# A change to a kernel

A Trainium2 kernel in Tile. Each change is traced through the code before it is run; then its result is given, and at the end why.

## The inputs

From the reference program:

~~~python
D_MODEL = 2048
BATCH = 1
SEQ = 512
DEPTH = 1
CHUNK = 64
N_MIXERS = 4
N_CONV_LAYERS = len(range(0, DEPTH, N_MIXERS))
N_POOL_LAYERS = len(range(1, DEPTH, N_MIXERS))
N_ATT_LAYERS = len(range(2, DEPTH, N_MIXERS))
N_SSM_LAYERS = len(range(3, DEPTH, N_MIXERS))
D_FF = 4 * D_MODEL
CONV_WIDTH = 3
POOL_WINDOWS = (2, 4, 8, 16)
N_POOL_GROUPS = len(POOL_WINDOWS)
POOL_GROUP = D_MODEL // N_POOL_GROUPS
ATT_HEAD_DIM = 128
ATT_HEADS = D_MODEL // ATT_HEAD_DIM
ATT_LEFT_CHUNKS = 8
ATT_PAD = ATT_LEFT_CHUNKS * CHUNK
ATT_BAND = ATT_PAD + CHUNK
REL_CLIP = 256
MASK_VALUE = -1e30
SSM_GROUP = 16
SSM_GROUPS = D_MODEL // SSM_GROUP
SSM_STATE = 64
SSM_BLOCK = 16
SSM_N_BLOCKS = SSM_GROUPS // SSM_BLOCK
DT_MIN = 1e-3
DT_MAX = 1e-1
RMS_EPS = 1e-6
kernel_name = 'interleaved_hybrid_streaming_encoder'
_drawn_inputs = setup_inputs
def setup_inputs(seed: int = 0) -> dict:
    key = jax.random.key(seed)
    ks = jax.random.split(key, 32)
    f32 = jnp.float32
    def nrm(k, shape, scale):
        return jax.random.normal(k, shape, f32) * scale
    nA, nB, nC, nD = N_CONV_LAYERS, N_POOL_LAYERS, N_ATT_LAYERS, N_SSM_LAYERS
    G, N = SSM_GROUPS, SSM_STATE
    inv_d = D_MODEL ** -0.5
    return {
        'x': nrm(ks[0], (BATCH, SEQ, D_MODEL), 1.0),
        'norm_mix': 1.0 + nrm(ks[1], (DEPTH, D_MODEL), 0.02),
        'norm_mlp': 1.0 + nrm(ks[2], (DEPTH, D_MODEL), 0.02),
        'mlp_w1': nrm(ks[3], (DEPTH, D_MODEL, D_FF), inv_d),
        'mlp_w2': nrm(ks[4], (DEPTH, D_FF, D_MODEL), D_FF ** -0.5),
        'conv_w_in': nrm(ks[5], (nA, D_MODEL, 3 * D_MODEL), inv_d),
        'conv_w': nrm(ks[6], (nA, CONV_WIDTH, D_MODEL), CONV_WIDTH ** -0.5),
        'conv_w_out': nrm(ks[7], (nA, D_MODEL, D_MODEL), inv_d),
        'pool_w_in': nrm(ks[8], (nB, D_MODEL, D_MODEL), inv_d),
        'pool_w_group': nrm(ks[9], (nB, N_POOL_GROUPS, POOL_GROUP, POOL_GROUP), POOL_GROUP ** -0.5),
        'pool_scale': 1.0 + nrm(ks[10], (nB, D_MODEL), 0.1),
        'att_w_qkv': nrm(ks[11], (nC, D_MODEL, 3 * D_MODEL), inv_d),
        'att_q_norm': 1.0 + nrm(ks[12], (nC, ATT_HEAD_DIM), 0.02),
        'att_k_norm': 1.0 + nrm(ks[13], (nC, ATT_HEAD_DIM), 0.02),
        'att_rel_bias': nrm(ks[14], (nC, ATT_HEADS, 2 * REL_CLIP + 1), 0.5),
        'att_w_out': nrm(ks[15], (nC, D_MODEL, D_MODEL), inv_d),
        'ssm_a_re': -0.5 + nrm(ks[16], (nD, G, N), 0.01),
        'ssm_a_im': math.pi * jnp.arange(N, dtype=f32) + nrm(ks[17], (nD, G, N), 0.01),
        'ssm_log_dt': jax.random.uniform(ks[18], (nD, G), f32, math.log(DT_MIN), math.log(DT_MAX)),
        'ssm_b_re': nrm(ks[19], (nD, G, N, SSM_GROUP), (2 * SSM_GROUP) ** -0.5),
        'ssm_b_im': nrm(ks[20], (nD, G, N, SSM_GROUP), (2 * SSM_GROUP) ** -0.5),
        'ssm_c_re': nrm(ks[21], (nD, G, SSM_GROUP, N), (2 * N) ** -0.5 * 4.0),
        'ssm_c_im': nrm(ks[22], (nD, G, SSM_GROUP, N), (2 * N) ** -0.5 * 4.0),
        'ssm_d': nrm(ks[23], (nD, D_MODEL), 1.0),
        'ssm_w_glu': nrm(ks[24], (nD, D_MODEL, 2 * D_MODEL), inv_d),
    }
def setup_inputs(seed=0):
    import zlib
    import numpy as np
    out = dict(_drawn_inputs(seed))
    spreads = {}
    factors = {'norm_mlp': 3.657}
    for name, (base, spread) in spreads.items():
        noise = np.random.default_rng([zlib.crc32(name.encode()), seed]).standard_normal(out[name].shape)
        drawn = base * np.exp(spread * noise) if base else spread * noise
        out[name] = __import__('jax').numpy.asarray(drawn.astype(out[name].dtype))
    for name, factor in factors.items():
        out[name] = (out[name] * factor).astype(out[name].dtype)
    return out
~~~

## The kernel

This version passes the check below.

~~~python
from contextlib import ExitStack
import concourse.bass as bass
import concourse.tile as tile
from concourse import mybir
from concourse.masks import make_identity
from concourse._compat import with_exitstack
F32 = mybir.dt.float32
F32R = mybir.dt.float32r
AF = mybir.ActivationFunctionType
ALU = mybir.AluOpType
P = 128
D = 2048
S = 512
DFF = 8192
KT = D // P
NP = KT // 2
HS = S // 2
GC = 256
XC = 512
NG = D // GC
NCH = DFF // D
QK = 4
WARM = 22
RING = 3
LEAD = 2
RMS_EPS = 1e-6
Y11, T1, T2, Y22, T3, Y21, T4, Y12 = range(8)
PLACE = {Y11: 0, Y12: 1, Y21: 2, Y22: 3, T1: 4, T2: 5, T3: 6, T4: 7}
HOME = {Y11: 0, Y12: 1, T1: 1, Y21: 2, Y22: 3}
X11, S1, S2, S4, S3, X12, X22 = range(7)
@with_exitstack
def trunk_kernel(
    ctx: ExitStack,
    tc: tile.TileContext,
    x: bass.AP,
    norm_mix: bass.AP,
    norm_mlp: bass.AP,
    mlp_w1: bass.AP,
    mlp_w2: bass.AP,
    conv_w_in: bass.AP,
    conv_w: bass.AP,
    conv_w_out: bass.AP,
    out: bass.AP,
):
    nc = tc.nc
    x, out = x[0], out[0]
    w_in, w_out = conv_w_in[0], conv_w_out[0]
    w1, w2 = mlp_w1[0], mlp_w2[0]
    act, dve, pe = nc.scalar, nc.vector, nc.tensor
    dram = ctx.enter_context(tc.tile_pool(name="dram", bufs=1, space=bass.MemoryType.DRAM))
    cst = ctx.enter_context(tc.tile_pool(name="cst", bufs=1))
    wp = ctx.enter_context(tc.tile_pool(name="wp", bufs=2))
    psum = ctx.enter_context(tc.tile_pool(name="psum", bufs=8, space=bass.MemoryType.PSUM))
    x_res = dram.tile([NG, P, 2 * S], F32, name="x_res")
    x_mid = [dram.tile([NG, P, 2 * S], F32, name=f"x_mid{i}") for i in range(NCH)]
    gated = dram.tile([NP, P, 8, HS], F32, name="gated")
    normed = dram.tile([NP, P, 8, HS], F32, name="normed")
    hidden = [dram.tile([NP, P, 8, HS], F32, name=f"hidden{i}") for i in range(NCH)]
    ident = cst.tile([P, P], F32, name="ident")
    ones = cst.tile([P, P], F32, name="ones")
    par = cst.tile([P, P], F32, name="par")
    rbc = cst.tile([P, S], F32, name="rbc")
    ssq = cst.tile([P, S], F32, name="ssq")
    cst.tile([P, 80], F32, name="ahead")
    quart = [cst.tile([P, 4, NP, HS], F32R, name=f"q_{n}") for n in ("hi", "lo")]
    sums = [cst.tile([P, 2, NP, HS], F32R, name=f"t_{n}") for n in ("hi", "lo")]
    cst.tile([P, 16], F32, name="behind")
    last_sum = [cst.tile([P, NP, HS], F32R, name=f"u_{n}") for n in ("hi", "lo")]
    def form(i):
        if i == T3:
            return last_sum
        return [quart[n][:, HOME[i]] if i in HOME else sums[n][:, i == T4] for n in range(2)]
    def gain(which, kt):
        return par[:, which * KT + kt : which * KT + kt + 1]
    def tap(i, kt):
        return par[:, (2 + i) * KT + kt : (2 + i) * KT + kt + 1]
    def split(hi, lo, src):
        act.copy(hi, src)
        dve.tensor_tensor(out=lo, in0=src, in1=hi.bitcast(F32), op=ALU.subtract)
    def bank():
        return psum.tile([P, S], F32, tag="acc", name="acc")
    def token_factors(tile):
        total = bank()
        pe.matmul(total, ones, ssq, start=True, stop=True)
        m, t = tile("m"), tile("t")
        dve.tensor_scalar(m, total, 1.0 / D, RMS_EPS, op0=ALU.mult, op1=ALU.add)
        act.activation(t, m, AF.Sqrt)
        dve.reciprocal(rbc, t)
        dve.tensor_tensor(out=t, in0=rbc, in1=rbc, op=ALU.mult)
        dve.tensor_tensor(out=t, in0=t, in1=m, op=ALU.mult)
        dve.tensor_scalar(t, t, -0.5, 1.5, op0=ALU.mult, op1=ALU.add)
        dve.tensor_tensor(out=rbc, in0=rbc, in1=t, op=ALU.mult)
    def load(w, r0, c0):
        r = wp.tile([P, KT, GC], F32, tag="r", name="r")
        for k in range(0, KT, QK):
            src = w[r0 + k * P : r0 + (k + QK) * P, c0 : c0 + GC]
            nc.sync.dma_start(r[:, k : k + QK, :], src.rearrange("(k p) c -> p k c", p=P))
        return r
    def operand(src, shape):
        hi = wp.tile(shape, F32R, tag="whi", name="whi", bufs=RING)
        lo = wp.tile(shape, F32R, tag="wlo", name="wlo", bufs=RING)
        split(hi, lo, src)
        return hi, lo
    def plain_operand(r, k0):
        return operand(r[:, k0 : k0 + QK, :], [P, QK, GC])
    def plain_products(acc, w, k0, k_first):
        hi, lo = w
        js, ks = range(2), range(QK)
        for j, k in [(j, k) for k in ks for j in js] if k_first else [(j, k) for j in js for k in ks]:
            cs, kt = slice(j * P, (j + 1) * P), k0 + k
            a, b = (quart[i][:, kt % 2 * 2 : kt % 2 * 2 + 2, kt // 2, :] for i in range(2))
            pe.matmul(acc[j], hi[:, k, cs], a, start=kt == 0, stop=False)
            pe.matmul(acc[j], hi[:, k, cs], b, start=False, stop=False)
            pe.matmul(acc[j], lo[:, k, cs], a, start=False, stop=kt == KT - 1)
    def quarters(r):
        v = r.rearrange("p (k h) c -> p k h c", h=2)
        x11, x12, x21, x22 = v[:, :, 0, :P], v[:, :, 1, :P], v[:, :, 0, P:], v[:, :, 1, P:]
        shape = [P, NP, P]
        s_a = wp.tile(shape, F32, tag="s", name="s")
        s_b = wp.tile(shape, F32, tag="s", name="s")
        def tt(o, a, b, op=ALU.subtract):
            dve.tensor_tensor(out=o, in0=a, in1=b, op=op)
        add = {
            S1: lambda: tt(s_a, x21, x22, ALU.add),
            S2: lambda: tt(s_b, s_a, x11),
            S4: lambda: tt(s_a, x12, s_b),
            S3: lambda: tt(x21, x11, x21),
        }
        src = {X11: x11, S1: s_a, S2: s_b, S4: s_a, S3: x21, X12: x12, X22: x22}
        return add, {i: lambda t=t: operand(t, shape) for i, t in src.items()}
    def differences(q):
        def tt(o, a, b):
            dve.tensor_tensor(out=q[:, o, :], in0=q[:, a, :], in1=q[:, b, :], op=ALU.subtract)
        tt(slice(4, 8, 2), slice(1, 4, 2), slice(0, 2))
        tt(5, 3, 4)
        tt(7, 2, 5)
    steps = []
    between = {}
    def at(i, fn, *args):
        between.setdefault(i, []).append((fn, args))
    loads = []
    def new_block(w, r0, c0, n):
        box = {"start": len(steps), "end": len(steps) + n}
        at(loads[-2]["end"] - LEAD - 1 if len(loads) > 1 else -1, lambda: box.update(r=load(w, r0, c0)))
        loads.append(box)
        return box
    def tile_c(box):
        box["c"] = mw.tile([P, 2, S], F32, tag="c", name="c")
        return box["c"]
    def plain(w, r0, c0):
        box = new_block(w, r0, c0, KT // QK)
        def multiply(op, k0):
            if k0 == 0:
                box["acc"] = [bank() for _ in range(2)]
            plain_products(box["acc"], op, k0, k_first=True)
        def out(k0):
            if k0 == KT - QK:
                c = tile_c(box)
                for j in range(2):
                    act.copy(c[:, j, :], box["acc"][j])
        for k0 in range(0, KT, QK):
            steps.append((
                lambda: None,
                lambda k0=k0: plain_operand(box["r"], k0),
                lambda op, k0=k0: multiply(op, k0),
                lambda k0=k0: out(k0),
            ))
        return box
    def fast(w, r0, c0, late=False):
        box = new_block(w, r0, c0, 7)
        t0, t1 = slice(0, HS), slice(HS, S)
        def add(i):
            if "made" not in box:
                box["made"] = quarters(box["r"])
            if late and i in (S1, S2):
                if i == S2:
                    box["made"][0][S1]()
                    box["made"][0][S2]()
            else:
                box["made"][0].get(i, lambda: None)()
        def multiply(op, i):
            if i == X11:
                bx, by, bz = (bank()[:, :HS] for _ in range(3))
                box["acc"] = {X11: bx, S1: bz, S2: bx, S4: bz, S3: bx, X12: by, X22: bx}
            acc = box["acc"][i]
            hi, lo = op
            f_hi, f_lo = form(i)
            for k in range(NP):
                first, last = k == 0 and i in (X11, S1, X12), k == NP - 1
                pe.matmul(acc, hi[:, k, :], f_hi[:, k, :], start=first, stop=False, skip_group_check=True)
                pe.matmul(acc, hi[:, k, :], f_lo[:, k, :], start=False, stop=False, skip_group_check=True)
                pe.matmul(acc, lo[:, k, :], f_hi[:, k, :], start=False, stop=last, skip_group_check=True)
        def out(i):
            acc = box["acc"][i]
            c = tile_c(box) if i == X11 else box["c"]
            o = {
                X11: c[:, 0, t0], S1: c[:, 1, t1], S2: c[:, 0, t1], S4: c[:, 0, t1],
                S3: c[:, 1, t1], X12: c[:, 0, t0], X22: c[:, 1, t0],
            }[i]
            if i in (S4, S3, X12):
                dve.tensor_tensor(out=o, in0=acc, in1=o, op=ALU.add)
            else:
                act.copy(o, acc)
        for i in (X11, X12, S2, S1, S3, S4, X22) if late else range(7):
            steps.append((
                lambda i=i: add(i),
                lambda i=i: box["made"][1][i](),
                lambda op, i=i: multiply(op, i),
                lambda i=i: out(i),
            ))
        return box
    def tile_q(name):
        return mw.tile([P, 8, HS], F32, tag="q", name=name, bufs=3)
    def tile_x(name="xt"):
        return mw.tile([P, 2, 16 + S], F32, tag="xt", name=name)
    def fetch(box, src, i):
        box[i] = tile_q("f")
        nc.sync.dma_start(box[i], src[:, :, PLACE[i], :].rearrange("k p t -> p k t"))
    def settle(box, i):
        split(*form(i), box.pop(i))
    def fetch_pairs(box, src, k, n):
        box[k] = tile_q("f")
        for i in range(n):
            nc.sync.dma_start(box[k][:, 4 * i : 4 * i + 4, :], src[k + i, :, :4, :])
    def settle_pairs(box, k, n):
        f = box.pop(k).rearrange("p (k q) t -> p q k t", q=4)[:, :, :n, :]
        split(*(quart[i][:, :, k : k + n, :] for i in range(2)), f)
    def settle_last(box):
        split(*(quart[i][:, :, NP - 1, :] for i in range(2)), box["q"][:, :4, :])
    def pass_over(last, first, src):
        s, f, box = last["start"], first["start"], {}
        at(s - 2, fetch_pairs, box, src, 0, 2)
        at(s, fetch_pairs, box, src, 2, 2)
        at(s + 1, settle_pairs, box, 0, 2)
        at(s + 1, fetch_pairs, box, src, 4, 2)
        at(s + 2, settle_pairs, box, 2, 2)
        at(s + 3, settle_pairs, box, 4, 2)
        at(s + 3, fetch_pairs, box, src, 6, 1)
        at(f, settle_pairs, box, 6, 1)
        at(f, settle_last, last)
        box = {}
        at(f + 1, fetch, box, src, T2)
        at(f + 2, fetch, box, src, T3)
        at(f + 3, settle, box, T2)
        at(f + 3, fetch, box, src, T1)
        at(f + 3, settle, box, T3)
        at(f + 3, fetch, box, src, T4)
        at(f + 4, settle, box, T1)
        at(f + 6, settle, box, T4)
    def exchange(start, src, reads):
        box = {}
        for i in range(7):
            at(start + reads[i], fetch, box, src, i)
        for i, t in enumerate((2, 3, 4, 6, 9, 10, 11)):
            at(start + t, settle, box, i)
    wide = lambda t: t.unsqueeze(1).to_broadcast([P, 2, S])
    flat = lambda t: t.rearrange("p i t -> p (i t)")
    def tt(o, a, b, op):
        dve.tensor_tensor(out=o, in0=a, in1=b, op=op)
    def keep(box, dst):
        nc.sync.dma_start(dst, box["q"])
    def conv(n, box_c, box_v, d):
        e = box_v["end"]
        def product():
            tt(box_v["c"], box_c["c"], box_v["c"], ALU.mult)
        def factor():
            u = box_v["u"] = tile_x("u")
            dve.memset(u[:, :, 14:16], 0.0)
            tt(u[:, :, 16:], box_v["c"], wide(ssq), ALU.mult)
        def taps():
            u = box_v["u"]
            cv = box_v["cv"] = tile_x("cv")[:, :, :S]
            for j in range(2):
                act.activation(cv[:, j, :], u[:, j, 14 : 14 + S], AF.Copy, scale=tap(0, 2 * n + j))
                for i in (1, 2):
                    dve.scalar_tensor_tensor(
                        out=cv[:, j, :], in0=u[:, j, 14 + i : 14 + i + S], scalar=tap(i, 2 * n + j),
                        in1=cv[:, j, :], op0=ALU.mult, op1=ALU.add,
                    )
        at(e, product)
        at(e + d, factor)
        at(e + d + 1, taps)
    def gate(n, box_v, box, d):
        def product():
            q = box["q"] = tile_q("q")
            tt(box["c"], box["c"], box_v["cv"], ALU.mult)
            tt(q[:, :4, :].rearrange("p (i h) t -> p i (h t)", h=2), box["c"], wide(rbc), ALU.mult)
        at(box["end"] + d, product)
        at(box["end"] + d, lambda: differences(box["q"]))
        at(box["end"] + d + 1, keep, box, gated[n])
    def residual(n, box, d):
        def fetch_x():
            box["x"] = tile_x()[:, :, :S]
            nc.sync.dma_start(box["x"], x_res[n].rearrange("p (i t) -> p i t", i=2))
        def product():
            q, xt = tile_q("q"), box["x"]
            box["q"] = q
            tt(xt, box["c"], xt, ALU.add)
            for j in range(2):
                act.activation(
                    q[:, 2 * j : 2 * j + 2, :].rearrange("p h t -> p (h t)"), xt[:, j, :], AF.Copy,
                    scale=gain(1, 2 * n + j),
                )
            differences(q)
        def rest():
            xt, c = box["x"], box["c"]
            nc.sync.dma_start(x_mid[0][n].rearrange("p (i t) -> p i t", i=2), xt)
            act.activation(c, xt, AF.Square)
            for j in range(2):
                if n + j == 0:
                    tt(ssq, c[:, 0, :], c[:, 1, :], ALU.add)
                elif n:
                    tt(ssq, ssq, c[:, j, :], ALU.add)
        at(box["start"] + 1, fetch_x)
        at(box["end"] + d, product)
        at(box["end"] + d + 1, keep, box, normed[n])
        at(box["end"] + d + 1, rest)
    def squared_relu(n, box):
        def product():
            c = box["c"]
            q = box["q"] = tile_q("q")
            dve.scalar_tensor_tensor(out=c, in0=c, scalar=0.0, in1=wide(rbc), op0=ALU.max, op1=ALU.mult)
            act.activation(q[:, :4, :].rearrange("p q t -> p (q t)"), flat(c), AF.Square)
        at(box["end"] + 2, product)
        at(box["end"] + 3, lambda: differences(box["q"]))
        at(box["end"] + 4, keep, box, hidden[n // NP][n % NP])
    def add_up(ch, n, box):
        def fetch_x():
            box["x"] = tile_x()[:, :, :S]
            nc.sync.dma_start(box["x"], x_mid[ch][n].rearrange("p (i t) -> p i t", i=2))
        def product():
            tt(box["c"], box["c"], box["x"], ALU.add)
        def finish():
            c = box["c"]
            o = tile_q("o").rearrange("p a t -> p (a t)")[:, : S // P * GC]
            o = o.rearrange("p (b c) -> p b c", b=S // P)
            for b in range(0, S // P, 2):
                pt = bank()
                for i in range(2):
                    for j in range(2):
                        pe.transpose(
                            pt[:, i * GC + j * P : i * GC + (j + 1) * P],
                            c[:, j, (b + i) * P : (b + i + 1) * P], ident,
                        )
                act.copy(o[:, b : b + 2, :].rearrange("p b c -> p (b c)"), pt)
            nc.sync.dma_start(out[:, n * GC : (n + 1) * GC].rearrange("(b p) c -> p b c", p=P), o)
        at(box["start"] + 2, fetch_x)
        at(box["end"] + 2, product)
        if ch < NCH - 1:
            at(box["end"] + 3, lambda: nc.sync.dma_start(x_mid[ch + 1][n], flat(box["c"])))
        else:
            at(box["end"] + 4, finish)
    parts = [D, 2 * D, 0]
    with tc.tile_pool(name="xin", bufs=2) as xin:
        rows = xin.tile([5 * KT, P], F32, name="rows", bufs=1)
        dve.memset(ones, 1.0)
        dve.memset(rows, 0.0)
        make_identity(nc, ident)
        act.dma_start(rows[:KT], norm_mix[0].rearrange("(k p) -> k p", p=P))
        act.dma_start(rows[KT : 2 * KT], norm_mlp[0].rearrange("(k p) -> k p", p=P))
        act.dma_start(rows[2 * KT :], conv_w[0].rearrange("t (k p) -> (t k) p", p=P))
        warm = bank()
        for _ in range(WARM):
            pe.matmul(warm[:, :P], ones, ones, start=True, stop=True)
        pc = bank()
        pe.transpose(pc[:, : 5 * KT], rows, ident[: 5 * KT, : 5 * KT])
        dve.tensor_copy(par[:, : 5 * KT], pc[:, : 5 * KT])
        acc_n = [[bank() for _ in range(2)] for _ in range(2)]
        r_n = [wp.tile([P, KT, GC], F32, tag="r", name="r") for _ in range(2)]
        XK = XC // P
        for c in range(D // XC):
            xn = xin.tile([P, S // P, XC], F32, tag="xn", name="xn")
            for b in range(S // P):
                nc.sync.dma_start(
                    xn[:, b, :], x[b * P : (b + 1) * P, c * XC : (c + 1) * XC]
                )
            for i in range(2):
                src = w_in[c * XC : (c + 1) * XC, parts[i] : parts[i] + GC]
                nc.sync.dma_start(
                    r_n[i][:, c * XK : (c + 1) * XK, :], src.rearrange("(k p) c -> p k c", p=P)
                )
            for j in range(0, XK, 2):
                xs = xin.tile([P, 2, S], F32, tag="xs", name="xs")
                for i in range(2):
                    kt = c * XK + j + i
                    pt = bank()
                    for b in range(S // P):
                        pe.transpose(
                            pt[:, b * P : (b + 1) * P], xn[:, b, (j + i) * P : (j + i + 1) * P], ident
                        )
                    hi, lo = (quart[n][:, 2 * i : 2 * i + 2, kt // 2, :] for n in range(2))
                    pt = pt.rearrange("p (h t) -> p h t", h=2)
                    act.activation(hi, pt, AF.Copy, scale=gain(0, kt))
                    dve.scalar_tensor_tensor(
                        out=lo, in0=pt, scalar=gain(0, kt), in1=hi.bitcast(F32),
                        op0=ALU.mult, op1=ALU.subtract,
                    )
                    dve.tensor_copy(xs[:, i, :].rearrange("p (h t) -> p h t", h=2), pt)
                    if kt == 0:
                        act.activation(ssq, xs[:, i, :], AF.Square)
                    else:
                        sq = xin.tile([P, S], F32, tag="sq", name="sq")
                        act.activation(sq, xs[:, i, :], AF.Square)
                        tt(ssq, ssq, sq, ALU.add)
                nc.sync.dma_start(x_res[(c * XK + j) // 2], flat(xs))
            for i in range(2):
                plain_products(acc_n[i], plain_operand(r_n[i], c * XK), c * XK, k_first=c == 0)
        token_factors(lambda name: xin.tile([P, S], F32, tag="sq", name=name))
        tt(ssq, rbc, rbc, ALU.mult)
    mw = ctx.enter_context(tc.tile_pool(name="mw", bufs=2, reuse_waits="tile"))
    def early():
        for i in range(2):
            c = tile_c(boxes[i])
            for j in range(2):
                act.copy(c[:, j, :], acc_n[i][j])
    def normed_quarter(box, i):
        for k in range(NP):
            act.activation(box[i][:, k, :], box[i][:, k, :], AF.Copy, scale=gain(0, 2 * k + (i in (Y21, Y22))))
    boxes = [{"end": 0}, {"end": 0}]
    at(0, early)
    trios = []
    for n in range(NG):
        trio = []
        for i in range(3):
            if n == 0 and i < 2:
                trio.append(boxes[i])
            elif (n, i) in ((0, 2), (1, 0), (NG - 1, 2)):
                trio.append(plain(w_in, 0, parts[i] + n * GC))
            else:
                trio.append(fast(w_in, 0, parts[i] + n * GC, late=(n, i) == (1, 1)))
            if i == 1:
                conv(n, *trio, 0 if n in (0, NG - 1) else 2)
        gate(n, *trio[1:], 0 if n in (0, NG - 1) else 2)
    in_last = trio[2]
    x_q = x_res.rearrange("n p (q t) -> n p q t", q=4)
    hb = {}
    def fetch_h(i):
        hb[i] = tile_q("f")
        nc.sync.dma_start(hb[i], x_q[:, :, PLACE[i], :].rearrange("k p t -> p k t"))
    def difference(o, a, b):
        tt(hb[o], hb[a], hb[b], ALU.subtract)
    def settle_h(i, o):
        split(*form(o), hb.pop(i))
    at(0, fetch_h, Y12)
    at(0, fetch_h, Y11)
    at(1, normed_quarter, hb, Y12)
    at(1, normed_quarter, hb, Y11)
    at(1, fetch_h, Y22)
    at(2, difference, Y11, Y12, Y11)
    at(2, normed_quarter, hb, Y22)
    at(3, difference, Y12, Y22, Y12)
    at(3, settle_h, Y12, T3)
    at(4, difference, Y22, Y22, Y11)
    at(5, fetch_h, Y21)
    at(5, lambda: split(*form(T2), hb[Y22]))
    at(7, normed_quarter, hb, Y21)
    at(8, settle_h, Y11, T1)
    at(9, difference, Y21, Y21, Y22)
    at(10, settle_h, Y21, T4)
    at(in_last["start"] - 9, fetch_h, Y12)
    at(in_last["start"] - 6, normed_quarter, hb, Y12)
    at(in_last["start"] - 4, settle_h, Y12, Y12)
    for n in range(NG):
        if n in (0, NG - 1):
            box = plain(w_out, 0, n * GC)
        else:
            box = fast(w_out, 0, n * GC, late=n == 1)
        if n == 0:
            pass_over(in_last, box, gated)
        if n == NG - 1:
            back = {}
            at(box["start"] - 8, fetch, back, gated, Y12)
            at(box["start"] - 4, settle, back, Y12)
        residual(n, box, 0 if n >= NG - 2 else 2)
    for n in range(DFF // GC):
        last, box = box, fast(w1, 0, n * GC, late=n == 1) if n else plain(w1, 0, n * GC)
        if n == 0:
            pass_over(last, box, normed)
            at(box["start"] + 2, token_factors, lambda name: tile_x(name)[:, 0, :S])
        if n == DFF // GC - 1:
            exchange(box["start"], hidden[0], (-2, -1, 2, 3, 4, 5, 6))
        squared_relu(n, box)
    for ch in range(NCH):
        if ch:
            exchange(box["start"], hidden[ch], (-2, -1, 0, 2, 3, 4, 6))
        for n in range(NG):
            box = fast(w2, ch * D, n * GC)
            add_up(ch, n, box)
    def extra(i):
        for fn, args in between.get(i, ()):
            fn(*args)
    with tc.manual_schedule():
        extra(-1)
        made = []
        for i in range(-LEAD - 1, len(steps)):
            if i >= 0:
                steps[i][2](made.pop(0))
            if i >= 1:
                steps[i - 1][3]()
            if i + LEAD + 1 < len(steps):
                steps[i + LEAD + 1][0]()
            if 0 <= i + LEAD < len(steps):
                made.append(steps[i + LEAD][1]())
            if i >= 0:
                extra(i)
        steps[-1][3]()
        for i in range(len(steps), max(between) + 1):
            extra(i)
_INS = [
    "x", "norm_mix", "norm_mlp", "mlp_w1", "mlp_w2", "conv_w_in", "conv_w", "conv_w_out",
]
_OUTS = [((1, S, D), "float32")]
def kernel(**inputs):
    import numpy as _np
    import concourse.bacc as _bacc
    import concourse.tile as _tile
    from concourse import mybir as _mybir
    from concourse.bass_utils import run_bass_kernel_spmd as _run
    nc = _bacc.Bacc("TRN2", target_bir_lowering=False, num_devices=1, dynamic_dma_scratch_size=1024)
    arrays, args = {}, []
    for name in _INS:
        a = _np.ascontiguousarray(inputs[name])
        arrays[f"in_{name}_dram"] = a
        args.append(nc.dram_tensor(f"in_{name}_dram", a.shape, _mybir.dt.from_np(a.dtype), kind="ExternalInput").ap())
    for i, (shape, dtype) in enumerate(_OUTS):
        dt = _mybir.dt.from_np(_np.dtype(dtype))
        args.append(nc.dram_tensor(f"out_{i}_dram", shape, dt, kind="ExternalOutput").ap())
    with _tile.TileContext(nc) as tc:
        trunk_kernel(tc, *args)
    r = _run(nc, [arrays], core_ids=[0])
    got = tuple(r.results[0][f"out_{i}_dram"] for i in range(len(_OUTS)))
    return got[0]
~~~

## The check

Each version is built for the chip and then run in the instruction-level simulator with its race detector on. The run must end, and the outputs must be finite and agree with the reference within bounds. A version can fail by a data race, a semaphore race, a deadlock, NaN or inf, wrong values, a read of memory that it has not written, or a refusal by the build. The simulator fills memory that was never written with NaN and refuses most reads of bytes that still belong to an earlier tile. Tile gives a tile its slot at its first write; tiles of one tag take their slots in the order in which the code first writes them, while other ready work may be reordered; a deadlock over slots is found when the kernel is built.

## Change 1, to the kernel above

~~~diff
--- before.py
+++ after.py
@@ -227,6 +227,13 @@
         split(*(quart[i][:, :, k : k + n, :] for i in range(2)), f)
     def settle_last(box):
         split(*(quart[i][:, :, NP - 1, :] for i in range(2)), box["q"][:, :4, :])
+    def fetch_most(box, src, i):
+        box[i] = tile_q("f")
+        nc.sync.dma_start(box[i][:, : NP - 1, :], src[: NP - 1, :, PLACE[i], :].rearrange("k p t -> p k t"))
+    def settle_most(box, i):
+        split(*(f[:, : NP - 1, :] for f in form(i)), box.pop(i)[:, : NP - 1, :])
+    def settle_rest(last, i):
+        split(*(f[:, NP - 1, :] for f in form(i)), last["q"][:, PLACE[i], :])
     def pass_over(last, first, src):
         s, f, box = last["start"], first["start"], {}
         at(s - 2, fetch_pairs, box, src, 0, 2)
@@ -234,19 +241,23 @@
         at(s + 1, settle_pairs, box, 0, 2)
         at(s + 1, fetch_pairs, box, src, 4, 2)
         at(s + 2, settle_pairs, box, 2, 2)
+        at(s + 2, fetch_pairs, box, src, 6, 1)
         at(s + 3, settle_pairs, box, 4, 2)
-        at(s + 3, fetch_pairs, box, src, 6, 1)
+        sums = {}
+        at(s + 3, fetch_most, sums, src, T2)
         at(f, settle_pairs, box, 6, 1)
         at(f, settle_last, last)
-        box = {}
-        at(f + 1, fetch, box, src, T2)
-        at(f + 2, fetch, box, src, T3)
-        at(f + 3, settle, box, T2)
-        at(f + 3, fetch, box, src, T1)
-        at(f + 3, settle, box, T3)
-        at(f + 3, fetch, box, src, T4)
-        at(f + 4, settle, box, T1)
-        at(f + 6, settle, box, T4)
+        at(f, fetch_most, sums, src, T3)
+        at(f + 1, settle_most, sums, T2)
+        at(f + 1, settle_rest, last, T2)
+        at(f + 1, fetch_most, sums, src, T4)
+        at(f + 2, settle_most, sums, T3)
+        at(f + 2, settle_rest, last, T3)
+        at(f + 2, fetch_most, sums, src, T1)
+        at(f + 3, settle_most, sums, T4)
+        at(f + 3, settle_rest, last, T4)
+        at(f + 4, settle_most, sums, T1)
+        at(f + 4, settle_rest, last, T1)
     def exchange(start, src, reads):
         box = {}
         for i in range(7):
@@ -430,7 +441,7 @@
                 trio.append(fast(w_in, 0, parts[i] + n * GC, late=(n, i) == (1, 1)))
             if i == 1:
                 conv(n, *trio, 0 if n in (0, NG - 1) else 2)
-        gate(n, *trio[1:], 0 if n in (0, NG - 1) else 2)
+        gate(n, *trio[1:], 5 if n == 0 else 0 if n == NG - 1 else 2)
     in_last = trio[2]
     x_q = x_res.rearrange("n p (q t) -> n p q t", q=4)
     hb = {}
@@ -450,16 +461,16 @@
     at(2, normed_quarter, hb, Y22)
     at(3, difference, Y12, Y22, Y12)
     at(3, settle_h, Y12, T3)
+    at(3, fetch_h, Y21)
     at(4, difference, Y22, Y22, Y11)
-    at(5, fetch_h, Y21)
     at(5, lambda: split(*form(T2), hb[Y22]))
     at(7, normed_quarter, hb, Y21)
     at(8, settle_h, Y11, T1)
     at(9, difference, Y21, Y21, Y22)
     at(10, settle_h, Y21, T4)
     at(in_last["start"] - 9, fetch_h, Y12)
-    at(in_last["start"] - 6, normed_quarter, hb, Y12)
-    at(in_last["start"] - 4, settle_h, Y12, Y12)
+    at(in_last["start"] - 5, normed_quarter, hb, Y12)
+    at(in_last["start"] - 3, settle_h, Y12, Y12)
     for n in range(NG):
         if n in (0, NG - 1):
             box = plain(w_out, 0, n * GC)
~~~

### Trace

1. The diff, hunk by hunk.
 - New `fetch_most`, `settle_most`, `settle_rest`: tag "q" tiles (3 slots) written and read in rows 0..6; row 7 comes from `last["q"]`.
 - `pass_over`: the 6,1 pair fetch moves from s+3 to s+2; T2 is fetched at s+3, T3 at f, T4 at f+1, T1 at f+2; settles run at f+1..f+4, each with a `settle_rest`.
 - `gate` for n == 0 has d = 5 instead of 0; this touches "q", "c" (2 slots) and "xt" (2 slots).
 - `fetch_h` of Y21 moves from 5 to 3; tag "q".
 - Y12 before `in_last`: `normed_quarter` moves to start-5 and settle to start-3.

2. Are the partial tiles read where unwritten? `fetch_most` writes `box[i][:, : NP - 1, :]`, rows 0..6, and `settle_most` reads `[:, : NP - 1, :]`, the same rows. `settle_rest` reads `last["q"][:, PLACE[i], :]`, planes 4..7 (T1 4, T2 5, T3 6, T4 7). Those come from `differences(q)`: `slice(4, 8, 2)` writes 4 and 6, then 5, then 7. In the gate case they are written at f, registered ahead of `pass_over`; in the residual case inside `product` at f with d = 0. The first read is at f+1. All bytes are written.

3. Do the DRAM rows exist? For `gated`, row 6 is kept at (s-14)+2+1 = s-11. For `normed`, n = NG-2 has d = 0, so its keep is at s+1, and the row 6 fetch is now at s+2, T2 at s+3. Both reads follow the write in code, and Tile tracks the dependence. Row 7 is no longer read back from DRAM here.

4. "q" slots in `pass_over`, gated case. s-2: f0; s: f1; s+1: f0 settled, f2; s+2: f1 settled, f3; s+3: f2 settled, T2. At f: the gate's q fills the third slot, f3 is settled, T3 comes in. At f+1 T2 is settled before T4; at f+2 T3 is settled before T1, while q still lives. Live at f+2: q, T4, T1, three in all. Would T1 be forced onto q's slot by strict rotation? The old code had Y21 fetched at 5 while Y11 and Y22, older tiles, lived to 8 and 9, so slots come from whichever is free. In the normed case, at s the tiles are f0, q of NG-2 and f1; the keep and settle at s+1 precede f2. The tag fits.

5. Are the targets overwritten while still in use? T2 and T4 go to `sums`, T3 to `last_sum`, last used by the fast block ending at step s-1; earliest settle f+1. T1 goes to `quart` place 1, read by the plain block's steps f..f+3; its settle is at f+4, after `steps[f+3][2]`. The next block is late: X11 at f+4, X12 f+5, S2 (T2) f+6, S1 (T1) f+7, S3 (T3) f+8, S4 f+9, X22 (T4) f+10. Each settle is earlier.

6. Y12 before `in_last`: place 1 last serves T1 at S1, step s-6 of the preceding fast block; the settle at s-3 is later, and the plain block reads it from s. Its "q" slot is released at s-3, before f0 at s-2. No hazard.

7. The beginning, tag "q". At 0: Y12 in A, Y11 in B; at 1: Y22 in C. At 3 Y12 is settled, A is freed, and Y21 is fetched there. Y11 lives to 8, Y22 to 9, Y21 to 10. The gate's q at index 4+5 = 9 takes B, freed at 8. Enough for "q". A gate at the old index 4 would have found no slot.

8. The same delay holds other tiles. `gate` reads `box["c"]` and `box_v["cv"]` until 9. For "xt": u is dead at 1, cv lives to 9, the next u is at 15+2 = 17. Two slots suffice.

9. Tag "c", two slots by `mw` `bufs=2`. Block (0,2) is plain, steps 0..3, end 4; (1,0) is plain, steps 4..7, end 8; (1,1) is fast and late, steps 8..14, its first step X11. Tiles:
 - `boxes[0]` and `boxes[1]`: written in `early` at 0, both dead after the conv product and factor at 0.
 - c of (0,2): `steps[3][3]`, called at trip 4. Old last use: gate at 4. New: gate at 9.
 - c of (1,0): `steps[7][3]`, trip 8. Last use: conv product at e = 15.
 - c of (1,1): `tile_c(box) if i == X11`, `steps[8][3]`, trip 9.
 At trip 9 both slots are held, by (0,2) and (1,0). In a trip `steps[i - 1][3]()` precedes `extra(i)`, so the third tile's first write comes in code before the gate that releases (0,2).

10. Does that wait resolve across engines, as it does for the `exchange` fetches, where a DMA waits on the sync queue for an ACT/DVE settle written later? Trip 9 by queue:
 - PE: products of step 9.
 - ACT: `act.copy(o, acc)` for X11 of (1,1), needing a "c" slot.
 - DVE: `steps[12][0]`, S3's addition.
 - `steps[11][1]`, operand S1: `act.copy(hi, src)` on ACT, behind the copy above; then DVE subtracts `hi.bitcast(F32)` from src, needing that hi.
 - `extra(9)`: DVE `tt(box["c"], box["c"], box_v["cv"], ALU.mult)`, then the product with `wide(rbc)`; only after both is (0,2)'s c free.
 The Trainium skill's PSUM page states that ScalarE and VectorE queues are strict FIFO. With each engine's instructions kept in code order, the X11 copy waits for the gate; the gate stands behind the lo subtraction; that waits for the hi copy; the hi copy stands behind the X11 copy. A closed cycle.

11. Could another path break it? (1,0)'s slot frees only at 15, further on. Lifting the gate's DVE work ahead of the lo subtraction would break the cycle, but the whole emission is inside `with tc.manual_schedule()`, whose name and the carefully placed indices point to code order; its implementation is not printed. In the old code the gate at 4 freed the slot five trips earlier, and for middle n, d = 2 frees it at end+2, before the block two ahead writes X11 at end+8.

12. Weighing. The row 7 handling, the "q" count and the target overwrites hold. The fault met first is three live "c" tiles in two slots at trip 9, with ACT and DVE waiting on each other. The forecast is a deadlock over slots, found when the kernel is built; the remaining doubt is whether ready work is reordered here.

Verdict before the run: it deadlocks (chance of passing: 14 in 100).

### Result

The version deadlocked.

~~~text
DeadlockException: Deadlock detected!
Tile c_982 (needed by I-983, InstTensorCopy from kernel.py::203) is waiting for a slot of tag 'c' (without tag= or offset=, a tile's tag is its name) of pool 'mw' (bufs=2); all of that tag's slots are held by c_811, c_949.
If the tiles on a line above must be live at the same time, raise bufs= for their tag or give some of them another tag.
  line 539, in kernel: with _tile.TileContext(nc) as tc:
~~~

## Trying a fix

Steps 9 and 10 found it: `c_982` is (1,1)'s third live "c", while `c_811` and `c_949` match (0,2) and (1,0). The gate must run by trip 8, hence d = 4; Y11 must then leave "q" at 7, because the gate precedes its settle at 8.

~~~diff
--- before.py
+++ after.py
@@ -442,5 +442,5 @@
             if i == 1:
                 conv(n, *trio, 0 if n in (0, NG - 1) else 2)
-        gate(n, *trio[1:], 5 if n == 0 else 0 if n == NG - 1 else 2)
+        gate(n, *trio[1:], 4 if n == 0 else 0 if n == NG - 1 else 2)
     in_last = trio[2]
     x_q = x_res.rearrange("n p (q t) -> n p q t", q=4)
@@ -466,5 +466,5 @@
     at(5, lambda: split(*form(T2), hb[Y22]))
     at(7, normed_quarter, hb, Y21)
-    at(8, settle_h, Y11, T1)
+    at(7, settle_h, Y11, T1)
     at(9, difference, Y21, Y21, Y22)
     at(10, settle_h, Y21, T4)
~~~

At trip 8 the gate frees (0,2)'s "c" before `steps[8][3]` writes (1,1)'s at trip 9. Y11's slot is free after 7, so "q" then holds Y22, Y21 and the gate's q: three. T1 overwrites `quart` place 1 at 7, after `steps[7][2]`, its last plain reader, and before S1 at step 11. The later `pass_over` counts also fit three slots. An unseen fault there is the remaining risk, and a small one. Chance of passing: 88 in 100.

The patched version passed the check.

The run confirms that the gate at 8 ends the deadlock; it was in the simulator, not on a chip. The patch cures the fault. It gives up one trip of the gate's delay, and T1's settle moves to 7, which no run tested alone. "Y11 must then leave" overstates: registering the gate at 8 behind `settle_h` would also free that slot first. No further place to mend shows in the code.

## Why change 1 failed

A tile takes its slot at its first write, and one tag's tiles are first written in code order, by the check's rules. With `bufs=2` in `mw`, the release of one of the two tiles that hold the slots has to be reachable without passing that write. (1,0)'s comes only at 15, so here it had to be (0,2)'s. The old gate, with d = 0, read (0,2)'s "c" for the last time long before (1,1) wrote its own; d = 5 put that read behind the write.

On a chip. The build stops while the instructions are being ordered, so no program exists and nothing reaches a chip.

The trace in hindsight. Steps 9 and 10 decided it and hold. The doubt left in steps 11 and 12, whether ready work is reordered under `manual_schedule`, is answered for this case: no reordering escaped the wait.

The patched version keeps the row 7 handling and the "q" schedule of steps 2 to 7, apart from the first gate's "q" tile at 8 instead of 9 and Y11's release at 7 instead of 8. Step 7's remark that a gate at 4 would find no "q" slot was not run.

To carry over. When a change delays the last read of a pooled tile under a manual schedule, count every tag that the delayed code holds, not only the tag being rearranged. Within the trip, check whether the next tile's first write is emitted before or after that read. A write emitted first is not yet a deadlock: follow the queues, as step 10 does, to see whether every release that could give it a slot has to wait for that write.
